# A change to a kernel

A Trainium2 kernel in raw Bass. Each change is traced through the code before it is run; then its result is given, and at the end why.

## The inputs

From the reference program:

~~~python
D_MODEL = 1024
BATCH = 1
SEQ = 256
DEPTH = 2
N_MIXERS = 2
N_CONV = (DEPTH + 1) // 2
N_ATTN = DEPTH // 2
CONV_WIDTH = 31
N_HEADS = 8
HEAD_DIM = D_MODEL // (2 * N_HEADS)
V_DIM = 2 * HEAD_DIM
Q_BLOCK = 128
NUM_BUCKETS = 32
MAX_EXACT = NUM_BUCKETS // 2
MAX_DISTANCE = 128
D_FF = int(math.ceil(8 * D_MODEL / 3 / 256) * 256)
PLE_DIM = 256
EPS = 1e-6
DEPTH_2 = 1
CHUNK = 64
SGU_BLOCK = 128
D_A = 1024
A_GROUPS = 8
A_GROUP_DIM = D_A // A_GROUPS
D_B = 1024
POOL_WINDOWS = (2, 4, 8, 16)
B_GROUPS = len(POOL_WINDOWS)
B_GROUP_DIM = D_B // B_GROUPS
D_C = 1024
CONV_WIDTH_2 = 3
N_BRANCH = 3
SPLIT_SIZES = (D_A, D_A, D_A, D_B, D_B, D_C, D_C, D_C, D_C, N_BRANCH * D_MODEL)
N_IN = sum(SPLIT_SIZES)
SPLIT_OFFSETS = tuple(int(o) for o in np.cumsum(SPLIT_SIZES)[:-1])
RMS_EPS = 1e-6
LN_EPS = 1e-5
_drawn_inputs = setup_inputs
def setup_inputs(seed=0):
    out = dict(first_inputs(seed))
    for name, value in second_inputs(seed + 1).items():
        if name != "x":
            out[name + "_2"] = value
    return out
def setup_inputs(seed=0):
    import zlib
    import numpy as np
    out = dict(_drawn_inputs(seed))
    spreads = {}
    factors = {'conv_b_pw1': 3.064,
     'conv_ln_b': 3.394,
     'attn_q_norm_g': 2.681,
     'attn_k_norm_g': 2.743,
     'attn_lambda_k2': 4.135,
     'ple_norm_g': 5.14,
     'sgu_ln_g_2': 8.0,
     'sgu_ln_b_2': 48.807,
     'sgu_b_2': 8.0,
     'pool_b_2': 8.0,
     'pool_scale_2': 3.62,
     'conv_b_2': 50.073,
     'attn_lambda_k1': 2.856}
    for name, (base, spread) in spreads.items():
        noise = np.random.default_rng([zlib.crc32(name.encode()), seed]).standard_normal(out[name].shape)
        drawn = base * np.exp(spread * noise) if base else spread * noise
        out[name] = __import__('jax').numpy.asarray(drawn.astype(out[name].dtype))
    for name, factor in factors.items():
        out[name] = (out[name] * factor).astype(out[name].dtype)
    return out
~~~

## The kernel

This version passes the check below. Parts that the changes do not touch are left out, as marked.

~~~python
import math
from contextlib import ExitStack
import numpy as np
import concourse.bass as bass
from concourse import mybir
F32 = mybir.dt.float32
F32R = mybir.dt.float32r
I32 = mybir.dt.int32
ALU = mybir.AluOpType
ACT = mybir.ActivationFunctionType
AX = mybir.AxisListType.X
P = 128
SEQ, D = 256, 1024
# ... lines 14 to 19 left out
HD = 64
# ... lines 21 to 26 left out
HALF = 2048
RAW, SPLIT = 4, 3
# ... lines 29 to 36 left out
G, NPIECE = {}, 0
for _name, _n in STREAM:
    G[_name] = NPIECE
    NPIECE += _n
# ... lines 41 to 44 left out
PCOL, PCOLS = {}, 0
# ... lines 46 to 58 left out
def build(nc, ws, x_tok, p_feat, par, rows, lam_rows, rel, onehot, sgu_w, pool_m, toep, u_scr, out):
    ctx = ExitStack()
    with ctx:
# ... lines 62 to 65 left out
        raw = sb("raw", [P, RAW, HALF])
        w_hi = sb("w_hi", [P, SPLIT, HALF], F32R)
        w_lo = sb("w_lo", [P, SPLIT, HALF], F32R)
# ... lines 69 to 73 left out
        prm = sb("prm", [P, PCOLS])
# ... lines 75 to 78 left out
        p_t1 = sb("p_t1", [P, 2, SEQ])
        lam_t = sb("lam_t", [P, 4, HD])
# ... lines 81 to 108 left out
        p_t0 = view(9456, 2, SEQ)
# ... lines 110 to 161 left out
        raw_loaded = [sem(f"raw_loaded{s}") for s in range(RAW)]
        hi_done, lo_done, w_used = sem("hi_done"), sem("lo_done"), sem("w_used")
# ... lines 164 to 167 left out
        def S(name):
            if name not in ev:
                ev[name] = sem(name)
            return ev[name]
        def lo_ready(eng, g):
            if g == 0:
                eng.wait_ge(S("first_lo_b"), 1)
            elif g in POOL_LO:
                eng.wait_ge(S("lo_pool"), POOL_LO.index(g) + 1)
            else:
                eng.wait_ge(lo_done, g - len([p for p in POOL_LO if p < g]))
        def staged(key):
            return stage_x[:, job_no[key], :] if key[0] == "x" else stage[:, job_no[key] % 2, :]
        def col(name, i=0, n=1):
            return prm[:, PCOL[name] + i:PCOL[name] + i + n]
        filled = {}
        jobs = {}
        job_no = {}
        block = ctx.enter_context(nc.Block())
        @block.sync
# ... lines 188 to 194 stand in the diff
                    sp.wait_ge(S("ld_u0"), 128)
                sp.dma_start(raw[:, g % RAW, :], ws[g]).then_inc(raw_loaded[g % RAW], 16)
            for n_ in range(2):
                sp.wait_ge(S("out_ready_0"), n_ + 1)
                sp.dma_start(out[0:P, n_ * 512:(n_ + 1) * 512], av[:, 0, n_ * 512:(n_ + 1) * 512]).then_inc(S("stored"), 16)
            sp.wait_ge(S("out_left"), 1)
            sp.dma_start(out[P:2 * P, 0:512], av[:, 1, 0:512]).then_inc(S("stored"), 16)
            sp.wait_ge(S("stored"), 64)
        def bcast(src, i, n=1):
            return bass.AP(src.tensor, i * D, [[0, P], [D, n], [1, D]]) if n > 1 else \
                bass.AP(src.tensor, i * D, [[0, P], [1, D]])
        @block.tensor
        def _(pe):
            released = [None] * 8
            frees = [0] * 8
            count = {"filled": 0, "gain": 0}
            def begin(b):
                if released[b]:
                    pe.wait_ge(*released[b])
            def end(key, b, ins, piece=None, release=None):
# ... lines 215 to 234 left out
            def token_chunk(key, g0, a_hi, a_lo, ready=None, between=None, release=None, hooks={}, at=0):
                for a in range(2):
                    lo_ready(pe, g0 + a)
                    s = (g0 + a) % SPLIT
                    for t in range(TT):
# ... lines 240 to 244 left out
                        for k in range(4):
                            c = slice(k * 512, (k + 1) * 512)
                            ins = mm3(banks[b][:, :], tok(a_hi, 4 * a + k, t), tok(a_lo, 4 * a + k, t),
                                      w_hi[:, s, c], w_lo[:, s, c], a == 0 and k == 0, a == 1 and k == 3)
# ... lines 249 to 252 left out
                        for step in hooks.get((a, t), ()):
                            step()
# ... lines 255 to 281 left out
            def projection_part(layer, g, b, t, n):
                begin(b)
                for k in range(2):
                    c = slice(k * D + n * 512, k * D + (n + 1) * 512)
                    ins = mm3(banks[b][:, :], tok(z_hi, KB - 2 + k, t), tok(z_lo, KB - 2 + k, t),
                              w_hi[:, g % SPLIT, c], w_lo[:, g % SPLIT, c], k == 0, k == 1)
# ... lines 288 to 296 left out
            def feature_piece(key, g, b, release=None, ready=None):
                lo_ready(pe, g)
                begin(b)
                for c in range(2):
                    for k in range(KB):
# ... lines 302 to 304 left out
                        ins = mm3(banks[b][:, c * SEQ:(c + 1) * SEQ], w_hi[:, g % SPLIT, w], w_lo[:, g % SPLIT, w],
# ... lines 306 to 311 left out
            def ffn(layer, m):
# ... lines 313 to 324 left out
                def down(q):
                    for a in range(2 if q < 5 else 1):
# ... lines 327 to 330 left out
                        for n in range(2):
                            for t in range(TT):
# ... lines 333 to 335 left out
                                for k in range(2):
                                    c = slice(k * D + n * 512, k * D + (n + 1) * 512)
                                    zk = (2 * i + k) % KB
                                    ins = mm3(banks[b][:, :], tok(z_hi, zk, t), tok(z_lo, zk, t),
                                              w_hi[:, g % SPLIT, c], w_lo[:, g % SPLIT, c],
# ... lines 341 to 348 left out
                        if q == 4 and a == 0:
                            hidden_job(GU - 1)
                for i in range(GU):
                    token_chunk(("gu", layer, i), g0 + gu_at(i), x_hi, x_lo, ready=ready_from(m) if i == 0 else None,
                                release=lambda t: (S("hidden"), 2 * (GU * layer + i) + t + 1),
                                between=(lambda: hidden_job(i - 1)) if i else None,
                                hooks=later(m, 1) if i == 0 else {})
                    if i >= 2 and i % 2 == 0:
                        down(i // 2 - 1)
                down(5)
            def ple(layer, m):
                g0 = G[f"ple{layer}"]
                token_chunk(("ple", layer, 0), g0, x_hi, x_lo, ready=ready_from(m), hooks=later(m, 1))
                token_chunk(("ple", layer, 1), g0 + 2, x_hi, x_lo, between=lambda: h_jobs(m + 1, 0))
            def keep_warm(times, b):
                begin(b)
                for _ in range(times):
                    pe.transpose(banks[b][:, 0:P], ident[:, :], ident[:, :])
            def keep_busy(times, b):
                begin(b)
# ... lines 369 to 375 stand in the diff
            pe.wait_ge(S("ld_bias"), 32)
            begin(4)
            end("bias", 4, pe.matmul(banks[4][0:HEADS, 0:384], rel_t[:, :], onehot_t[:, :], start=True, stop=True))
            keep_busy(5, 7)
            def first_piece():
                b = (0, 5)
                for n in range(2):
                    wait_job(("x", n, 0), ("x", n, 1))
                    pe.wait_ge(S(("first_lo_a", "first_lo_b")[n]), 1)
                    for c in range(2):
                        if n == 0:
                            begin(b[c])
                        for k in range(4 * n, 4 * n + 4):
                            w = slice(k * 256 + c * P, k * 256 + (c + 1) * P)
                            ins = mm3(banks[b[c]][:, 0:SEQ], w_hi[:, 0, w], w_lo[:, 0, w], x_hi[:, k, :], x_lo[:, k, :],
                                      k == 0, k == KB - 1)
                end(("pw1", 0), 0, ins, 0, (S("u"), 1))
                released[5] = (S("u"), 1)
            def pw1(f):
                q = PW_AT[f]
# ... lines 396 to 462 left out
            def by_feature(key, g0, release):
                for a in range(2):
                    lo_ready(pe, g0 + a)
                    s = (g0 + a) % SPLIT
                    for k in range(4):
                        z_ready(4 * a + k)
                        for t in range(TT):
# ... lines 470 to 472 left out
                            ins = mm3(banks[t][:, :], tok(z_hi, 4 * a + k, t), tok(z_lo, 4 * a + k, t),
                                      w_hi[:, s, c], w_lo[:, s, c], a == 0 and k == 0, a == 1 and k == 3)
# ... lines 475 to 483 left out
            def logits(hd):
                def go():
                    j, b0 = hd % 4, 4 + 2 * (hd % 2)
                    for c in range(2):
                        begin(b0 + c)
                        r = slice(c * HD, (c + 1) * HD)
                        pe.matmul(banks[b0 + c][:, 0:SEQ], q_f[r, j, P:SEQ], k_f[r, j, :], start=True, stop=True)
                        ins = pe.matmul(banks[b0 + c][:, SEQ:384], q_f[r, j, 0:P], k_f[r, j, 0:P], start=True, stop=True)
                        end(("lg", hd, c), b0 + c, ins, release=(S("lg_read"), 2 * hd + c + 1))
                return go
            def group_logits(hd):
                def go():
                    hg = hd // 4
                    wait_job(("qk", hg, 0, 0), ("qk", hg, 0, 1), ("qk", hg, 1, 0), ("qk", hg, 1, 1))
                    logits(hd)()
                return go
            def weights(hd):
                def go():
                    pe.wait_ge(S("w_mix"), hd + 1)
                    n = job_no[("w", hd)] = len(job_no)
                    b = 2 + n % 2
                    begin(b)
                    for k in range(3):
                        ins = pe.transpose(banks[b][:, k * P:(k + 1) * P], wt[:, hd % 2, k * P:(k + 1) * P], ident[:, :])
                    end(("tr", "w", hd), b, ins, release=(S("w_copied"), hd + 1))
                return go
            def values(pair):
                def go():
# ... lines 512 to 520 stand in the diff
                        pe.matmul(t1, w[:, P:2 * P], vv[:, 1, d], start=False, stop=True)
                        ins = pe.matmul(t0, w[:, 2 * P:3 * P], vv[:, 0, d], start=True, stop=True)
                    end(("pv", pair), b, ins)
                return go
            def qk_jobs(hg, i):
                def go():
                    for t in range(TT):
                        transpose_job(("qk", hg, i, t), qk_t[:, i, t, :], (S("qk_normed"), 4 * hg + 2 * i + t + 1), False)
                return go
            g = G["qkv"]
            token_chunk(("q", 0), g, x_hi, x_lo, ready=ready_from(2), hooks=later(2, 1))
            token_chunk(("k", 0), g + 2, x_hi, x_lo)
            token_chunk(("q", 1), g + 4, x_hi, x_lo,
                        hooks={(0, 1): [qk_jobs(0, 0)], (1, 0): [qk_jobs(0, 1)], (1, 1): [group_logits(0), logits(1)]})
            token_chunk(("k", 1), g + 6, x_hi, x_lo,
                        hooks={(0, 0): [logits(2)], (0, 1): [weights(0)], (1, 0): [logits(3)]})
            token_chunk(("v", 0), g + 8, x_hi, x_lo, release=lambda t: (S("v_copied"), t + 1),
                        hooks={(0, 0): [weights(1)], (0, 1): [qk_jobs(1, 0)], (1, 0): [weights(2)]})
# ... lines 539 to 545 stand in the diff
                    transpose_job(("o", n, t), oo[:, t, n * 512:(n + 1) * 512], (S("o_normed"), 2 * n + t + 1), False)
            projection(1, G["proj1"], (4, 5, 6, 7), between=lambda: o_jobs(0))
            def o_ready(a, t):
                wait_job(("o", a, t))
            token_chunk(("wo", 0), G["wo"], z_hi, z_lo, ready=o_ready, hooks={(0, 0): [lambda: o_jobs(1)]}, release=h_release(3, 0))
            token_chunk(("wo", 1), G["wo"] + 2, z_hi, z_lo, between=lambda: h_jobs(3, 0), release=h_release(3, 1))
            ffn(1, 3)
            ple(1, 4)
            for name in ("av", "au"):
                for n in range(2):
                    token_chunk((name, n), G[name] + 2 * n, x_hi, x_lo,
                                ready=ready_from(5) if name == "av" and n == 0 else None,
                                hooks=later(5, 1) if name == "av" and n == 0 else {})
            begin(4)
            pe.wait_ge(S("diag"), 2)
            for t in range(TT):
                ins = pe.matmul(banks[4][:, t * P:(t + 1) * P], ones[:, :], diag[:, t, :], start=True, stop=True)
            end("r_row", 4, ins)
            token_chunk(("az", 0), G["az"], x_hi, x_lo)
            pe.wait_ge(S("sgu_masked"), 1)
# ... lines 566 to 613 left out
            for n in range(2):
                for t in range(TT):
                    b = 4 * n + t
                    begin(b)
                    for w in (2 * n, 2 * n + 1):
                        for k in range(2):
                            c = slice((2 * w + k) * 256, (2 * w + k + 1) * 256)
                            ins = mm3(banks[b][:, (w % 2) * 256:(w % 2 + 1) * 256], tok(z_hi, 2 * w + k, t),
                                      tok(z_lo, 2 * w + k, t), w_hi[:, g % SPLIT, c], w_lo[:, g % SPLIT, c],
# ... lines 623 to 643 left out
        def take(eng, key):
            s, v, b, _ = filled[key]
            eng.wait_ge(s, v)
            return banks[b], bank_free[b]
        def freed(eng, key):
            eng.wait_ge(*filled[key][3])
        @block.gpsimd
        def _(pool):
            n = [0]
            def link(ins):
                n[0] += 1
                ins.then_inc(pool_step, 1)
                pool.wait_ge(pool_step, n[0])
            link(pool.memset(ident[:, :], 0.0))
            pool.affine_select(out=ident[:, :], in_=ident[:, :], compare_op=ALU.not_equal, fill=1.0, base=0,
                               pattern=[[-1, P]], channel_multiplier=1).then_inc(S("consts"), 1)
            pool.memset(ones[:, :], 1.0).then_inc(S("consts"), 1)
            pool.memset(inv_d, 1.0 / D).then_inc(S("consts"), 1)
            pool.memset(u_pad[:, :, TAPS - 1 + SEQ:PADDED], 0.0)
            pool.memset(u_pad[:, :, 0:TAPS - 1], 0.0).then_inc(S("consts"), 1)
# ... lines 664 to 670 stand in the diff
            def build_taps(i):
                at = PCOL["dw_q"] + ROUNDS * QUADS * i
                pool.tensor_tensor(taps_of[:, i, :, :, :].rearrange("p q j c -> p (q j) c"),
                                   lanes.unsqueeze(1).to_broadcast([P, ROUNDS * QUADS, LANE]),
                                   prm[:, at:at + ROUNDS * QUADS].unsqueeze(2).to_broadcast([P, ROUNDS * QUADS, LANE]),
                                   ALU.mult).then_inc(S("taps_built"), 1)
            def low(g):
                pool.wait_ge(hi_done, g + 1)
                pool.tensor_tensor(w_lo[:, g % SPLIT, :], raw[:, g % RAW, :], w_hi[:, g % SPLIT, :].bitcast(F32),
# ... lines 680 to 689 stand in the diff
            low(4)
            build_taps(0)
            low(5)
            build_taps(1)
            pool.wait_ge(S("p_hi"), 1)
            pool.tensor_tensor(z_lo[:, KB - 2:KB, :], p_t0, z_hi[:, KB - 2:KB, :].bitcast(F32), ALU.subtract) \
                .then_inc(S("p_split"), 1)
            pool.dma_start(row_b2, bcast(rows, 0)).then_inc(S("ld_b2"), 16)
            low(6)
            build_taps(2)
            low(7)
            build_taps(3)
            low(8)
            pool.wait_ge(S("conv"), 2)
            link(pool.tensor_tensor(y_part, y[:, 0, :], y[:, 1, :], ALU.add))
            pool.wait_ge(S("conv_pe"), 1)
            link(pool.tensor_tensor(y_part, y_part, y[:, 4, :], ALU.add))
            low(9)
            pool.wait_ge(S("conv"), 3)
            pool.tensor_tensor(y_part, y_part, y[:, 2, :], ALU.add).then_inc(S("y_part"), 1)
# ... lines 710 to 725 left out
            pool.dma_start(toep_t[:, :, 0:SEQ], bass.AP(toep.tensor, P - 1, [[383, P], [P * 384, HEADS], [1, SEQ]])) \
                .then_inc(S("ld_toep"), 16)
            pool.dma_start(toep_t[:, :, SEQ:384], bass.AP(toep.tensor, 2 * P - 1, [[383, P], [P * 384, HEADS], [1, P]])) \
# ... lines 729 to 739 left out
            for n_ in range(4):
                pool.wait_ge(S("qk_ss"), 2 * n_ + 2)
                c = slice(16 + 16 * (n_ % 2), 32 + 16 * (n_ % 2))
                link(pool.tensor_scalar(qk_v, st[:, c], 1.0 / HD, EPS, ALU.mult, ALU.add))
# ... lines 744 to 757 left out
            pool.wait_ge(S("lo_pool"), len(POOL_LO))
            pool.wait_ge(S("r_done"), 6)
            pool.memset(sgu_t[HD:P, :, 0:HD], 0.0).then_inc(S("sgu_masked"), 1)
            pool.wait_ge(S("h_done"), 24)
            pool.dma_start(pm, pool_m).then_inc(S("ld_pm"), 16)
            pool.wait_ge(S("sgu_ready"), 2)
            pool.dma_start(pool_row, bcast(rows, 3, 2)).then_inc(S("ld_pool"), 16)
            for t in range(TT):
                for q in range(2):
                    freed(pool, ("mixed", t, q))
            pool.dma_start(final_row, bcast(rows, 5)).then_inc(S("ld_final"), 16)
            for t in range(TT):
                pool.wait_ge(S("h_ss"), 25 + t)
                link(pool.tensor_scalar(st2[:, 58 + t:59 + t], st[:, t:t + 1], D * EPS, None, ALU.add))
            for t in range(TT):
                pool.wait_ge(S("h_ss"), 27 + t)
                link(pool.tensor_tensor(st[:, 8 + t:9 + t], st2[:, 58 + t:59 + t], st[:, 2 + t:3 + t], ALU.add))
                pool.tensor_tensor(st2[:, 12 + t:13 + t], st[:, 8 + t:9 + t], st2[:, 56:57], ALU.pow).then_inc(S("out_r"), 1)
        @block.scalar
        def _(act):
            fed = [0]
# ... lines 779 to 785 stand in the diff
                    fed[0] += 1
            def ahead(g):
                feed(g + SPLIT - 1)
            tables = [0]
            def table(func):
                c = 10 + tables[0]
                tables[0] += 1
                act.activation(st[:, c:c + 1], ident[:, 0:1], func)
            def split_hi(key, dst, k0, w):
                freed(act, ("tr",) + key)
                src = staged(key).rearrange("p (k c) -> p k c", k=4)
                act.activation(dst[:, k0:k0 + 4, w], src, ACT.Copy).then_inc(S("t_hi"), 1)
            def h_split(m, n):
                for t in range(TT):
                    split_hi((m, n, t), x_hi, 4 * n, slice(t * P, (t + 1) * P))
            def scaled_hi(m, n, t, gname):
                bank, _ = take(act, ("tr", m, n, t))
                for k in range(4):
                    ins = act.activation(x_hi[:, 4 * n + k, t * P:(t + 1) * P], bank[:, k * P:(k + 1) * P], ACT.Copy,
                                         scale=col(gname, 4 * n + k))
# ... lines 806 to 816 left out
            def plain_hi(key, dst, k0, w):
                bank, _ = take(act, ("tr",) + key)
                src = bank[:, :].rearrange("p (k c) -> p k c", k=4)
                act.activation(dst[:, k0:k0 + 4, w], src, ACT.Copy).then_inc(S("t_hi"), 1)
            def ffn(layer, m, gname):
                g0 = G[f"ffn{layer}"]
                def hidden_hi(i):
                    bank, _ = take(act, ("tr", "hid", layer, i))
                    k0 = (2 * i) % KB
                    act.activation(z_hi[:, k0:k0 + 2, :], bank[:, :].rearrange("p (k s) -> p k s", k=2),
                                   ACT.Copy).then_inc(S("t_hi"), 1)
# ... lines 828 to 857 left out
            def ple(layer, m):
                g0 = G[f"ple{layer}"]
                for n in range(2):
                    ahead(g0 + 2 * n)
                    if n:
                        h_split(m + 1, 0)
                        h_stats(m + 1, 0)
                    ahead(g0 + 2 * n + 1)
                    for t in range(TT):
                        bank, free = take(act, (("ple", layer, n), t))
                        if n == 0 and t == 0:
                            act.wait_ge(S("r_done"), m + 1)
                        if n:
                            act.wait_ge(S("gate_used"), 4 * layer + t + 1)
                        act.activation(gate_t[:, t, :], bank[:, :], ACT.Sigmoid,
                                       scale=st2[:, 2 * m + t:2 * m + t + 1]).then_inc(free, 1)
                h_stats(m + 1, 1)
                split_hi((m + 1, 1, 0), x_hi, 4, slice(0, P))
                feed(g0 + 6)
                split_hi((m + 1, 1, 1), x_hi, 4, slice(P, 2 * P))
            def p_split(layer):
                act.wait_ge(S(f"ld_p{layer}"), 16)
                act.activation(z_hi[:, KB - 2:KB, :], p_t1[:, :, :] if layer else p_t0, ACT.Copy).then_inc(S("p_hi"), 1)
            def proj_copy(layer):
                for t in range(TT):
# ... lines 883 to 889 stand in the diff
                act.wait_ge(S(f"ld_h{t}"), 16)
                act.activation(sq_x[:, t, :], h[:, t, :], ACT.Square, accum_out=st[:, 80 + t:81 + t]) \
                   .then_inc(S("x_ss"), 1)
# ... lines 893 to 908 stand in the diff
                if q >= 2:
                    act.wait_ge(S("u"), q - 1)
                src = bank[:, SEQ:2 * SEQ] if q else banks[5][:, 0:SEQ]
                act.activation(sig[:, q % 2, :], src, ACT.Sigmoid, bias=col("b_g", f)).then_inc(S("sig"), 1)
            def conv_out(f):
                bank, _ = take(act, ("conv", f))
                act.activation(y[:, f, :], bank[:, 0:SEQ], ACT.Identity, bias=col("dw_b", f)).then_inc(S("conv_pe"), 1)
            act.wait_ge(S("consts"), 4)
            def store(f):
                act.wait_ge(S("u"), PW_AT[f] + 1)
                act.dma_start(u_scr[f - CONV_PE], u_pad[:, slot[f], :]).then_inc(S("u_out"), 16)
            def spread(f):
                i = f - CONV_PE
                act.wait_ge(S("u_out"), 16 * (i + 1))
                if i >= 3:
                    take(act, ("conv", f - 3))
                for t0 in range(4):
                    act.dma_start(u_rows[i % 3][t0 * LANE:(t0 + 1) * LANE, :, :],
                                  bass.AP(u_scr.tensor, i * P * PADDED + t0, [[PADDED, LANE], [LANE * PADDED, QUADS], [1, SPREAD]])) \
                       .then_inc(S(f"ld_u{i % 3}"), 16)
# ... lines 929 to 961 left out
            for t, n_ in ((0, 0), (0, 1)):
                bank, free = take(act, ("proj", 0, t, n_))
                act.activation(pp[:, t, n_ * 512:(n_ + 1) * 512], bank[:, :], ACT.Copy).then_inc(free, 1)
            for i, (f0, f1) in enumerate(BLOCKS):
# ... lines 966 to 972 left out
                act.activation(z_hi[:, f0:f1, :], v_f[:, f0:f1, :], ACT.Copy).then_inc(S("v_hi"), 1)
            feed(G["pw2"] + 2)
            for t, n_ in ((1, 0), (1, 1)):
                bank, free = take(act, ("proj", 0, t, n_))
                act.activation(pp[:, t, n_ * 512:(n_ + 1) * 512], bank[:, :], ACT.Copy).then_inc(free, 1)
            ahead(G["pw2"] + 2)
            ahead(G["pw2"] + 3)
            h_split(0, 0)
            h_stats(0, 0)
            h_stats(0, 1)
            h_split(0, 1)
# ... lines 984 to 992 left out
            def qk_evac(hg, i, between=None):
                for t in range(TT):
# ... lines 995 to 999 left out
                    act.activation(qk_t[:, i, t, :], bank[:, :], ACT.Copy, scale=st2[:, 4 + t:5 + t]).then_inc(free, 1)
# ... lines 1001 to 1005 left out
            def qk_features(hg, i):
                for t in range(TT):
# ... lines 1008 to 1010 left out
                    act.activation((q_f, k_f)[i][:, :, t * P:(t + 1) * P],
                                   bank[:, :].rearrange("p (j s) -> p j s", j=4), ACT.Copy,
                                   scale=st[:, 92 + i:93 + i]).then_inc(free, 1)
            def exps(hd):
                act.wait_ge(S("lg_read"), 2 * hd + 2)
                v, c0 = lg[hd % 2], 4 * (hd % 2)
# ... lines 1017 to 1020 left out
            def weights(hd):
                bank, free = take(act, ("tr", "w", hd))
                act.activation(w_f[hd], bank[:, 0:384], ACT.Copy).then_inc(S("w_copied"), 1)
            def v_evac(hg, t):
                bank, free = take(act, (("v", hg), t))
                act.activation(vv[:, t, hg * 512:(hg + 1) * 512], bank[:, :], ACT.Copy, scale=st2[:, 4 + t:5 + t]) \
                   .then_inc(S("v_copied"), 1)
            def o_squares(pair):
                freed(act, ("pv", pair))
                for j in range(4):
                    t, hd, n_ = j // 2, 2 * pair + j % 2, 4 * pair + j
                    if n_ >= 2:
                        act.wait_ge(S("o_ss"), n_ - 1)
                    act.activation(sq_o[:, j % 2, :], oo[:, t, hd * P:(hd + 1) * P], ACT.Square,
                                   accum_out=st[:, 48 + 8 * (hd // 4) + 4 * t + hd % 4:
                                                49 + 8 * (hd // 4) + 4 * t + hd % 4]).then_inc(S("o_ss"), 1)
            def o_hi(n):
                for t in range(TT):
                    bank, _ = take(act, ("tr", "o", n, t))
                    act.activation(z_hi[:, 4 * n:4 * n + 4, t * P:(t + 1) * P], bank[:, :].rearrange("p (k c) -> p k c", k=4),
                                   ACT.Copy, scale=st[:, 95:96]).then_inc(S("t_hi"), 1)
# ... lines 1042 to 1052 left out
            weights(0)
# ... lines 1054 to 1056 left out
            weights(1)
# ... lines 1058 to 1062 left out
            weights(2)
# ... lines 1064 to 1067 left out
            weights(3)
# ... lines 1069 to 1071 left out
            weights(4)
            v_evac(1, 1)
            exps(7)
            weights(5)
            weights(6)
            o_squares(0)
            weights(7)
# ... lines 1079 to 1088 left out
            h_split(3, 0)
# ... lines 1090 to 1092 left out
            h_split(3, 1)
# ... lines 1094 to 1128 left out
            evac("bp", ACT.Copy, av, extra=lambda n, t: freed(act, ("mixed", 1, 1)))
            for n in range(2):
                if n:
                    for w in range(4):
                        bank, _ = take(act, ("pool", w))
                        act.activation(z_hi[:, 2 * w:2 * w + 2, :], bank[:, :].rearrange("p (k s) -> p k s", k=2),
                                       ACT.Copy).then_inc(S("t_hi"), 1)
# ... lines 1136 to 1158 left out
            for j in range(KB):
# ... lines 1160 to 1165 left out
                act.activation(c_h[:, s, :], bank[:, 0:SEQ], ACT.Copy).then_inc(S("c_hc"), 1)
# ... lines 1167 to 1170 left out
                act.activation(z_hi[:, j, :], c_f[:, s, :], ACT.Copy).then_inc(S("yc_hi"), 1)
# ... lines 1172 to 1184 left out
            ahead(NPIECE)
            h_stats(6, 0)
            def out_half(t, n_):
# ... lines 1188 to 1190 left out
                act.activation(av[:, t, c], av[:, t, c], ACT.Copy, scale=st2[:, 12 + t:13 + t]).then_inc(S(f"out_ready_{t}"), 1)
# ... lines 1192 to 1199 left out
        def _(dve):
            fed = [0]
# ... lines 1202 to 1206 left out
            def feed(to):
                while fed[0] <= min(to, NPIECE - 1):
                    g = fed[0]
                    fed[0] += 1
                    if g in POOL_LO:
                        continue
                    dve.wait_ge(hi_done, g + 1)
                    dve.tensor_tensor(w_lo[:, g % SPLIT, :], raw[:, g % RAW, :], w_hi[:, g % SPLIT, :].bitcast(F32),
                                      ALU.subtract).then_inc(lo_done, 1)
            def ahead(g):
                feed(g + SPLIT - 1)
            def rsqrt(src, v, yy, tmp, scale, eps, done, fill={}):
# ... lines 1219 to 1228 left out
                for j, step in enumerate(steps):
                    for i in range(len(src)):
                        if j:
                            dve.wait_ge(dve_step, at[i])
                        ins = step(i)
# ... lines 1234 to 1254 left out
            def split_lo(key, hi, lo, k0, w):
# ... lines 1256 to 1260 left out
                dve.tensor_tensor(lo[:, k0:k0 + 4, w], staged(key).rearrange("p (k c) -> p k c", k=4),
                                  hi[:, k0:k0 + 4, w].bitcast(F32), ALU.subtract).then_inc(S("x_split"), 1)
            def scaled_lo(m, n, t, gname):
# ... lines 1264 to 1267 left out
                for k in range(4):
                    w = slice(t * P, (t + 1) * P)
                    ins = dve.scalar_tensor_tensor(out=x_lo[:, 4 * n + k, w], in0=bank[:, k * P:(k + 1) * P],
                                                   scalar=col(gname, 4 * n + k), in1=x_hi[:, 4 * n + k, w].bitcast(F32),
                                                   op0=ALU.mult, op1=ALU.subtract)
                ins.then_inc(S("x_split"), 1)
            def h_split(m, n, gname):
                for t in range(TT):
                    gain_block((m, n, t), col(gname, 4 * n, 4))
                    if n and m in BY_TILE:
                        split_lo((m, n, t), x_hi, x_lo, 4 * n, slice(t * P, (t + 1) * P))
                for t in range(0 if n and m in BY_TILE else TT):
                    split_lo((m, n, t), x_hi, x_lo, 4 * n, slice(t * P, (t + 1) * P))
            def plain_lo(key, hi, lo, k0, w):
# ... lines 1282 to 1284 left out
                dve.tensor_tensor(lo[:, k0:k0 + 4, w], bank[:, :].rearrange("p (k c) -> p k c", k=4),
                                  hi[:, k0:k0 + 4, w].bitcast(F32), ALU.subtract).then_inc(free, 1)
            def ffn(layer, m, gname):
                g0 = G[f"ffn{layer}"]
                def hidden_lo(i):
# ... lines 1290 to 1293 left out
                    dve.tensor_tensor(z_lo[:, k0:k0 + 2, :], bank[:, :].rearrange("p (k s) -> p k s", k=2),
                                      z_hi[:, k0:k0 + 2, :].bitcast(F32), ALU.subtract).then_inc(free, 1)
# ... lines 1296 to 1328 left out
            def ple(layer, m, gname):
                g0 = G[f"ple{layer}"]
                for n in range(2):
                    ahead(g0 + 2 * n)
                    if n:
                        h_split(m + 1, 0, gname)
                    ahead(g0 + 2 * n + 1)
                    for t in range(TT):
                        freed(dve, (("ple", layer, n), t))
                        c = slice(n * 512, (n + 1) * 512)
                        dve.tensor_tensor(prod_t[:, t, :], gate_t[:, t, :], pp[:, t, c], ALU.mult).then_inc(S("gate_used"), 1)
                        dve.wait_ge(S("gate_used"), 4 * layer + 2 * n + t + 1)
                        dve.tensor_tensor(h[:, t, c], h[:, t, c], prod_t[:, t, :], ALU.add).then_inc(S("h_done"), 1)
                h_split(m + 1, 1, gname)
                feed(g0 + 6)
            def p_split(layer):
                dve.wait_ge(S("p_hi"), layer + 1)
                dve.tensor_tensor(z_lo[:, KB - 2:KB, :], p_t1[:, :, :] if layer else p_t0, z_hi[:, KB - 2:KB, :].bitcast(F32),
                                  ALU.subtract).then_inc(S("p_split"), 1)
            dve.wait_ge(S("consts"), 1)
            dve.tensor_reduce(lanes, ident[:, :].rearrange("p (s c) -> p c s", s=QUADS), AX, ALU.add).then_inc(S("lanes"), 1)
            dve.wait_ge(S("ld_par"), 16)
            dve.wait_ge(S("x_ss"), 2)
            dve.wait_ge(S("x_r"), 1)
# ... lines 1353 to 1361 stand in the diff
            for t in range(TT):
                gain_block(("x", 1, t), col("conv_g", 4, 4))
            for t in range(TT):
                split_lo(("x", 1, t), x_hi, x_lo, 4, slice(t * P, (t + 1) * P))
            feed(2)
            dve.wait_ge(S("consts"), 4)
            def gated(f):
                q = PW_AT[f]
                bank, free = take(dve, ("pw1", f))
                dve.wait_ge(S("sig"), q + 1)
                if f == CONV_PE + 3:
                    dve.wait_ge(S("u_out"), 16)
                dve.scalar_tensor_tensor(out=u_pad[:, slot[f], TAPS - 1:TAPS - 1 + SEQ], in0=bank[:, 0:SEQ], scalar=col("b_a", f),
                                         in1=sig[:, q % 2, :], op0=ALU.add, op1=ALU.mult).then_inc(S("u"), 1)
            def taps_on_vector(f, side):
                last = [0, 0]
                dve.wait_ge(S("u"), PW_AT[f] + 1)
                if f:
                    dve.wait_ge(S("conv"), f)
                sums = (banks[6][:, 0:SEQ], banks[6][:, SEQ:2 * SEQ])
# ... lines 1382 to 1411 left out
            for i in range(4):
                k = slice(2 * i, 2 * i + 2)
                dve.tensor_tensor(y[:, k, :], y[:, k, :], bank[:, 0:SEQ].unsqueeze(1).to_broadcast([P, 2, SEQ]),
                                  ALU.subtract).then_inc(S("centred"), 1)
# ... lines 1416 to 1431 left out
            def v_split(i):
# ... lines 1433 to 1435 left out
                dve.tensor_tensor(z_lo[:, k, :], v_f[:, k, :], z_hi[:, k, :].bitcast(F32), ALU.subtract) \
# ... lines 1437 to 1450 left out
            h_split(0, 0, "ffn_g0")
# ... lines 1452 to 1455 left out
            h_split(0, 1, "ffn_g0")
            ffn(0, 0, "ple_g0")
            dve.wait_ge(S("ld_lam"), 16)
            link(dve.tensor_tensor(lam_t[:, 0:4:2, :], lam_t[:, 0:4:2, :], lam_t[:, 1:4:2, :], ALU.mult))
            dve.tensor_reduce(st[:, 88:90], lam_t[:, 0:4:2, :], AX, ALU.add).then_inc(S("lam_sum"), 1)
            dve.tensor_scalar(st[:, 92:93], col("q_g"), HD ** -0.5, None, ALU.mult).then_inc(S("attn_small"), 1)
# ... lines 1462 to 1466 left out
            link(dve.tensor_tensor(st[:, 94:95], st[:, 91:92], st[:, 90:91], ALU.subtract))
# ... lines 1468 to 1470 left out
            def qk_sums(hg, i):
                for t in range(TT):
                    dve.wait_ge(S("qk_sq"), 4 * hg + 2 * i + t + 1)
                    c = 16 + 16 * i + 8 * t
                    dve.tensor_reduce(st[:, c:c + 8], sq_t[:, t, :].rearrange("p (g d) -> p g d", d=HD), AX, ALU.add) \
                       .then_inc(S("qk_ss"), 1)
            def qk_norm(hg, i):
                dve.wait_ge(S("qk_r"), 2 * hg + i + 1)
                for t in range(TT):
                    v = qk_t[:, i, t, :].rearrange("p (g d) -> p g d", d=HD)
                    c = 16 + 16 * i + 8 * t
                    dve.tensor_tensor(v, v, st2[:, c:c + 8].unsqueeze(2).to_broadcast([P, 8, HD]), ALU.mult) \
                       .then_inc(S("qk_normed"), 1)
            def masked(hd):
                v, c0 = lg[hd % 2], 64 + 4 * (hd % 2)
                if hd >= 2:
                    dve.wait_ge(S("w_mix"), hd - 1)
                for c in range(2):
                    bank, _ = take(dve, ("lg", hd, c))
                    for lo, w, k0, a in ((c * SEQ, SEQ, 0, 2 + c), (2 * SEQ + c * P, P, SEQ, c)):
                        ins = dve.tensor_tensor_reduce(v[:, lo:lo + w], bank[:, k0:k0 + w], toep_t[:, hd, k0:k0 + w],
                                                       -1.0, 3.0e38, ALU.add, ALU.min, st[:, c0 + a:c0 + a + 1])
                    ins.then_inc(S("lg_read"), 1)
            def mix(hd):
                dve.wait_ge(S("exps"), hd + 1)
                s, v, p = st[:, 72 + 4 * (hd % 2):76 + 4 * (hd % 2)], lg[hd % 2], hd % 2
                link(dve.reciprocal(rec[:, hd, :], s))
                link(dve.scalar_tensor_tensor(out=st2[:, 52 + 2 * p:54 + 2 * p], in0=rec[:, hd, 1:4:2], scalar=st[:, 94:95],
                                              in1=s[:, 0:4:2], op0=ALU.mult, op1=ALU.mult))
                if hd >= 2:
                    take(dve, ("tr", "w", hd - 2))
# ... lines 1502 to 1506 left out
            def o_evac(pair):
                bank, free = take(dve, ("pv", pair))
                dve.tensor_tensor(oo[:, :, 2 * pair * P:(2 * pair + 2) * P].rearrange("p t (h d) -> p t h d", h=2),
                                  bank[:, :].rearrange("p (t h d) -> p t h d", t=TT, h=2),
                                  rec[:, 2 * pair:2 * pair + 2, 0:4:2].rearrange("p h t -> p t h").unsqueeze(3)
# ... lines 1512 to 1518 left out
            def o_split(n_):
                for t in range(TT):
# ... lines 1521 to 1524 left out
                    dve.scalar_tensor_tensor(out=z_lo[:, k, c], in0=bank[:, :].rearrange("p (k c) -> p k c", k=4),
                                             scalar=st[:, 95:96], in1=z_hi[:, k, c].bitcast(F32), op0=ALU.mult,
                                             op1=ALU.subtract).then_inc(free, 1)
# ... lines 1528 to 1576 left out
            h_split(3, 0, "ffn_g1")
# ... lines 1578 to 1580 left out
            h_split(3, 1, "ffn_g1")
# ... lines 1582 to 1640 left out
            for w in range(4):
# ... lines 1642 to 1644 left out
                dve.tensor_tensor(z_lo[:, 2 * w:2 * w + 2, :], bank[:, :].rearrange("p (k s) -> p k s", k=2),
                                  z_hi[:, 2 * w:2 * w + 2, :].bitcast(F32), ALU.subtract).then_inc(free, 1)
# ... lines 1647 to 1685 left out
            for j in range(KB):
# ... lines 1687 to 1709 left out
                dve.tensor_tensor(z_lo[:, j, :], c_f[:, s, :], z_hi[:, j, :].bitcast(F32), ALU.subtract) \
# ... lines 1711 to 1749 left out
def kernel(**inputs):
# ... lines 1751 to 1753 left out
    ws = np.empty((NPIECE, P, HALF), np.float32)
# ... lines 1755 to 1758 left out
    def chunks(name, w):
        for i in range(w.shape[1] // 512):
            for k in range(2):
                ws[G[name] + 2 * i + k] = rows_cols(w, 4 * k, 4, slice(i * 512, (i + 1) * 512))
    pw1 = a["conv_w_pw1"][0]
    for q, f in enumerate(PW_ORDER):
        ws[G["pw1"] + q] = rows_cols(pw1, 0, KB, slice(f * P, (f + 1) * P), slice(D + f * P, D + (f + 1) * P))
    chunks("pw2", a["conv_w_pw2"][0])
    for l in range(2):
        ws[G[f"proj{l}"]] = rows_cols(a["ple_w_proj"][l], 0, 2, slice(0, D))
# ... lines 1769 to 1771 left out
        for i in range(GU):
            for k in range(2):
                ws[g0 + gu_at(i) + k] = rows_cols(both, 4 * k, 4, slice(i * 512, (i + 1) * 512))
            at = down_at(i // 2) + i % 2 if i < 10 else 32
            ws[g0 + at] = rows_cols(a["ffn_w_down"][l], 2 * i, 2, slice(0, D))
    qkv = a["attn_w_qkv"][0]
    order = [m * D + hg * 512 for m, hg in ((0, 0), (1, 0), (0, 1), (1, 1), (2, 0), (2, 1))]
    for i, c in enumerate(order):
        for k in range(2):
            ws[G["qkv"] + 2 * i + k] = rows_cols(qkv, 4 * k, 4, slice(c, c + 512))
# ... lines 1782 to 1785 left out
    for j in range(KB):
        for k, (one, two) in enumerate([(5, 7), (6, 8)]):
            ws[G["cc"] + 2 * j + k] = rows_cols(w_in, 0, KB, slice(one * D + j * P, one * D + (j + 1) * P),
                                                slice(two * D + j * P, two * D + (j + 1) * P))
    ws[G["poolw"]] = a["pool_w_2"][0].reshape(4, 2, P, 256).transpose(2, 0, 1, 3).reshape(P, HALF)
# ... lines 1791 to 1794 left out
    par = np.zeros((P, PCOLS), np.float32)
    def features(name, v):
        v = v.reshape(-1, P).T
        par[:, PCOL[name]:PCOL[name] + v.shape[1]] = v
# ... lines 1799 to 1814 left out
    par[:, PCOL["dw_w"]:PCOL["dw_w"] + KB * TAPS] =         a["conv_dw_w"][0].reshape(TAPS, KB, P).transpose(2, 1, 0).reshape(P, KB * TAPS)
    quads = np.zeros((4 * ROUNDS, D), np.float32)
    quads[0:TAPS] = a["conv_dw_w"][0]
    par[:, PCOL["dw_q"]:PCOL["dw_q"] + 4 * 32] = quads[:, CONV_PE * P:].reshape(ROUNDS, 4, 4, QUADS, LANE) \
        .transpose(1, 4, 2, 0, 3).reshape(P, 4 * 32)
    par[:, PCOL["c3_w"]:PCOL["c3_w"] + 24] = a["conv_w_2"][0].reshape(3, KB, P).transpose(2, 1, 0).reshape(P, 24)
    onehot, pool_m = constants()
    x = a["x"][0]
    arrays = {
        "ws": ws, "x_tok": x,
        "p_feat": a["p"][:, 0].transpose(0, 2, 1).reshape(2, 2, P, SEQ).transpose(0, 2, 1, 3),
        "par": par,
        "rows": np.concatenate([a["conv_b_pw2"], a["sgu_ln_g_2"], a["sgu_ln_b_2"], a["pool_b_2"], a["pool_scale_2"],
                                a["final_g_2"][None]]),
        "lam_rows": np.concatenate([a["attn_lambda_q1"], a["attn_lambda_k1"], a["attn_lambda_q2"],
# ... lines 1830 to 1841 left out
~~~

## The check

Each version is built for the chip and then run in the instruction-level simulator with its race detector on. The run must end, and the outputs must be finite and agree with the reference within bounds. A version can fail by a data race, a semaphore race, a deadlock, NaN or inf, wrong values, a read of memory that it has not written, or a refusal by the build. The simulator fills memory that was never written with NaN and refuses most reads of bytes that still belong to an earlier tile. The race detector takes semaphore waits and drains, with what follows from them, as order. Queue order serves between TensorE's matmuls and transposes, except in the row-tile case below; on another engine it does not order a compute instruction's write after an earlier compute instruction's read, whatever the distance. It also counts as data races, when nothing orders them, two engines on one PSUM bank and 32-partition quadrant, reads included; two matmuls from different row tiles of one tiling mode into one bank and quadrant; and two Pool instructions in which different Q7 cores both read or both write the same 16 partitions, the cores being counted from each operand's start partition. A wait on an engine's compute instruction covers its earlier compute instructions. Most reads of SBUF or PSUM bytes last written under another tensor's name are refused, padding included.

## Change 1, to the kernel above

~~~diff
--- before.py
+++ after.py
@@ -188,7 +188,10 @@
         def _(sp):
             for t in range(TT):
                 sp.dma_start(h[:, t, :], x_tok[t * P:(t + 1) * P, :]).then_inc(S(f"ld_h{t}"), 16)
-            for g in range(NPIECE):
+            sp.dma_start(prm[:, :], par).then_inc(S("ld_par"), 16)
+            for c in (slice(0, D), slice(D, HALF)):
+                sp.dma_start(raw[:, 0, c], ws[0][:, c]).then_inc(raw_loaded[0], 16)
+            for g in range(1, NPIECE):
                 if g >= RAW:
                     lo_ready(sp, g - RAW)
                 if g == HELD_PIECE:
@@ -369,7 +372,7 @@
                 for _ in range(times):
                     pe.matmul(banks[b][:, 0:P], ones[:, :], ident[:, :], start=True, stop=True)
             pe.wait_ge(S("consts"), 4)
-            keep_busy(23, 7)
+            keep_busy(19, 7)
             for n in range(2):
                 for t in range(TT):
                     transpose_job(("x", n, t), x_s[:, t, n * 512:(n + 1) * 512], (S(("x_scaled", "x_scaled_1")[t]), 1), True)
@@ -512,9 +515,9 @@
                     b = pair % 2
                     begin(b)
                     pe.wait_ge(S("v_copied"), 2 * (pair // 2) + 2)
-                    pe.wait_ge(S("w_copied"), 2 * pair + 2)
                     for i in range(2):
                         hd = 2 * pair + i
+                        pe.wait_ge(S("w_copied"), hd + 1)
                         w, d = w_f[hd], slice(hd * P, (hd + 1) * P)
                         t0, t1 = banks[b][:, i * P:(i + 1) * P], banks[b][:, (2 + i) * P:(3 + i) * P]
                         pe.matmul(t1, w[:, 0:P], vv[:, 0, d], start=True, stop=False)
@@ -539,7 +542,7 @@
             token_chunk(("v", 1), g + 10, x_hi, x_lo, release=lambda t: (S("v_copied"), t + 3),
                         hooks={(0, 0): [qk_jobs(1, 1)], (0, 1): [group_logits(4), logits(5)],
                                (1, 0): [weights(3), logits(6)], (1, 1): [weights(4), logits(7)]})
-            for step in (values(0), weights(5), weights(6), values(1), weights(7), values(2), values(3)):
+            for step in (values(0), weights(5), values(1), weights(6), values(2), weights(7), values(3)):
                 step()
             def o_jobs(n):
                 for t in range(TT):
@@ -664,7 +667,6 @@
             link(pool.memset(st2[:, 56:58], -0.5))
             pool.dma_start(rel_t[:, :], rel).then_inc(S("ld_bias"), 16)
             pool.dma_start(onehot_t[:, :], onehot).then_inc(S("ld_bias"), 16)
-            pool.dma_start(lam_t[:, :, :], bass.AP(lam_rows.tensor, 0, [[0, P], [HD, 4], [1, HD]])).then_inc(S("ld_lam"), 16)
             pool.wait_ge(S("x_ss"), 2)
             link(pool.tensor_scalar(st2[:, 60:62], st[:, 80:82], 1.0 / D, EPS, ALU.mult, ALU.add))
             pool.tensor_tensor(st2[:, 48:50], st2[:, 60:62], st2[:, 56:58], ALU.pow).then_inc(S("x_r"), 1)
@@ -680,10 +682,13 @@
                                    ALU.subtract).then_inc(S("lo_pool"), 1)
             pool.wait_ge(S("ld_par"), 16)
             pool.wait_ge(S("lanes"), 1)
-            pool.wait_ge(S("first_lo_a"), 1)
+            pool.wait_ge(S("first_hi"), 1)
+            pool.tensor_tensor(w_lo[:, 0, 0:D], raw[:, 0, 0:D], w_hi[:, 0, 0:D].bitcast(F32), ALU.subtract) \
+                .then_inc(S("first_lo_a"), 1)
             pool.wait_ge(hi_done, 1)
             pool.tensor_tensor(w_lo[:, 0, D:HALF], raw[:, 0, D:HALF], w_hi[:, 0, D:HALF].bitcast(F32), ALU.subtract) \
                 .then_inc(S("first_lo_b"), 1)
+            pool.dma_start(lam_t[:, :, :], bass.AP(lam_rows.tensor, 0, [[0, P], [HD, 4], [1, HD]])).then_inc(S("ld_lam"), 16)
             pool.wait_ge(lo_done, 1)
             low(2)
             low(3)
@@ -779,7 +784,7 @@
             def feed(to):
                 while fed[0] <= min(to, NPIECE - 1):
                     g = fed[0]
-                    act.wait_ge(raw_loaded[g % RAW], 16 * (g // RAW + 1))
+                    act.wait_ge(raw_loaded[g % RAW], 16 * (g // RAW + (1 if g % RAW else 2)))
                     if g >= SPLIT:
                         act.wait_ge(w_used, g - SPLIT + 1)
                     act.activation(w_hi[:, g % SPLIT, :], raw[:, g % RAW, :], ACT.Copy).then_inc(hi_done, 1)
@@ -883,7 +888,6 @@
                     for n in range(2):
                         bank, free = take(act, ("proj", layer, t, n))
                         act.activation(pp[:, t, n * 512:(n + 1) * 512], bank[:, :], ACT.Copy).then_inc(free, 1)
-            act.dma_start(prm[:, :], par).then_inc(S("ld_par"), 16)
             act.wait_ge(S("consts"), 1)
             table(ACT.Sigmoid)
             for t in range(TT):
@@ -893,16 +897,15 @@
             act.wait_ge(S("ld_par"), 16)
             act.wait_ge(S("x_r"), 1)
             act.activation(x_s[:, 0, :], h[:, 0, :], ACT.Copy, scale=st2[:, 48:49]).then_inc(S("x_scaled"), 1)
-            act.dma_start(p_t0, p_feat[0]).then_inc(S("ld_p0"), 16)
-            act.dma_start(p_t1[:, :, :], p_feat[1]).then_inc(S("ld_p1"), 16)
             act.wait_ge(raw_loaded[0], 16)
             act.activation(w_hi[:, 0, 0:D], raw[:, 0, 0:D], ACT.Copy).then_inc(S("first_hi"), 1)
             h_split("x", 0)
             act.activation(w_hi[:, 0, D:HALF], raw[:, 0, D:HALF], ACT.Copy).then_inc(hi_done, 1)
             fed[0] = 1
-            feed(1)
             h_split("x", 1)
             feed(2)
+            act.dma_start(p_t0, p_feat[0]).then_inc(S("ld_p0"), 16)
+            act.dma_start(p_t1[:, :, :], p_feat[1]).then_inc(S("ld_p1"), 16)
             def sigmoid(f):
                 q = PW_AT[f]
                 bank, _ = take(act, ("pw1", f))
@@ -1353,9 +1356,6 @@
             dve.tensor_scalar(x_s[:, 1, :], h[:, 1, :], st2[:, 49:50], None, ALU.mult).then_inc(S("x_scaled_1"), 1)
             for t in range(TT):
                 gain_block(("x", 0, t), col("conv_g", 0, 4))
-            dve.wait_ge(S("first_hi"), 1)
-            dve.tensor_tensor(w_lo[:, 0, 0:D], raw[:, 0, 0:D], w_hi[:, 0, 0:D].bitcast(F32), ALU.subtract) \
-                .then_inc(S("first_lo_a"), 1)
             fed[0] = 1
             for t in range(TT):
                 split_lo(("x", 0, t), x_hi, x_lo, 0, slice(t * P, (t + 1) * P))
~~~

### Trace

1. Hunks in order.
- SP: `prm` load moves to SP. Piece 0 becomes two DMAs, columns 0:1024 and 1024:2048 of `raw[:, 0]`, each adding 16 to `raw_loaded[0]`. The loop starts at 1.
- PE: `keep_busy` goes from 23 to 19 on bank 7.
- PE `values`: one `w_copied` wait per head.
- PE: the order of the `values`/`weights` steps changes (banks 0/1 and 2/3).
- Pool: the `lam_t` DMA moves after `first_lo_b`. The first half of `w_lo` slot 0 moves from the vector engine to Pool.
- ACT `feed`: the threshold for slot 0 becomes `16 * (g // RAW + 2)`.
- ACT: `prm` load removed, the `p_t0`/`p_t1` loads moved later, `feed(1)` removed.
- DVE: the `first_hi` wait and the first-half subtract are removed.

2. Semaphore arithmetic of `raw_loaded[0]`. Piece 0 brings 32. Pieces 4, 8 and 12 bring 48, 64 and 80. `feed` for g = 4 waits 16·(1+2) = 48, and for g = 8 waits 64. For g = 5, slot 1 holds one piece already, so it waits 32. These totals are right. `fed[0] = 1` skips g = 0, so piece 0 depends on its hand-written waits alone.

3. Does piece 0's first half wait for its own DMA? ACT has `act.wait_ge(raw_loaded[0], 16)` and then reads `raw[:, 0, 0:D]`. SP issues both halves back to back with no wait between, so both can be in flight on that semaphore. The Trainium skill's DMA page says a DMA's 16 is made of separate engine completions, and that two in-flight DMAs sharing a semaphore can fill a wait meant for the first. Being on one queue is no completion order. Sixteen can therefore come from a mixture of both halves. This wait is weak; whether the detector treats same-queue increments as interchangeable is not shown.

4. Does piece 0's second half wait for its DMA? The ACT lines in full are: `act.wait_ge(raw_loaded[0], 16)`, the activation of `0:D` into `w_hi` with `first_hi`, `h_split("x", 0)`, then `act.activation(w_hi[:, 0, D:HALF], raw[:, 0, D:HALF], ACT.Copy).then_inc(hi_done, 1)`. With both loads complete the semaphore is 32, yet nothing here asks for 32. Before the change one DMA filled all 2048 columns, so 16 covered both reads; now 16 can cover at most one DMA's worth.

5. Could `h_split("x", 0)` supply that order? It calls `split_hi` for t = 0 and 1, each doing `freed(act, ("tr",) + key)` and reading `stage_x`. Those wait on the vector engine's `gain_block` evacuation of PE transposes of `x_s`. That chain starts from `h` (loaded on `ld_h0`/`ld_h1`), `x_r` and `prm` (`ld_par`). None of these semaphores is raised by the second half-load, and `ld_par` belongs to an earlier SP DMA, which implies nothing about later ones. The chain gives time, but no ordering edge.

6. Does any other engine pass on a wait of 32? Pool waits `first_hi` (raised by the ACT read of half one), then `hi_done >= 1`, raised by the unguarded read itself. SP first waits for slot 0 at g = 4 through `lo_ready(sp, 0)`, meaning `first_lo_b`, later still. The first wait on slot 0 above 16 is the 48 in `feed` at g = 4. So the DMA write of `raw[:, 0, 1024:2048]`, 4096 bytes per partition, and the ACT read of it stand unordered. Pool's read of the same columns inherits the fault.

7. Is the moved Pool subtract itself ordered? It waits `first_hi`, reads `raw`/`w_hi` columns 0:1024 and writes `w_lo` with `first_lo_a`. PE waits `first_lo_a` for n = 0 and `first_lo_b` for n = 1. Both Pool subtracts cover partitions from 0, so core k writes the same 16 partitions each time. The vector engine's `fed[0] = 1` still skips piece 0. SP's reuse of raw slot 0 waits `first_lo_b`, and a wait on an engine's compute instruction covers its earlier compute instructions, so the first Pool read is covered as well.

8. Does moving `prm`, `p_t0` or `lam_t` lose a wait? `prm` still raises `ld_par` to 16, and ACT, Pool and DVE wait for it. `p_split` waits `ld_p0`/`ld_p1` at 16. DVE waits `ld_lam` at 16 before touching `lam_t`. Pool reaches its `lam_t` DMA after `first_lo_b`, with no dependence on attention. The lines saying what shares `p_t0`'s view are left out; a later load there shows no new conflict.

9. Do the reordered attention steps deadlock? `values(0)` needs `w_copied` 2, `values(1)` needs 4, `values(2)` needs 6 and `values(3)` needs 8. Transposes of heads 0 to 4 precede `values(0)`; head 5 precedes `values(1)`, head 6 `values(1)`'s successor `values(2)`, head 7 `values(3)`. ACT does `weights(5)`, `weights(6)`, `o_squares(0)`, `weights(7)`; `o_squares(0)` needs `pv` 0 evacuated, and PE issued that first. The weight banks still alternate, since no other transpose job enters between. The vector engine's placing of `o_evac` against `mix` is left out, so this closes on the printed lines only.

10. Per-head waits: for pair 0, hd = 0 waits 1 and hd = 1 waits 2, each before that head's `w_f` is read. `keep_busy(19, 7)` only repeats a legal matmul fewer times.

11. Weighing. The step 4 fault holds on every schedule: no wait orders the second half's load before its read, even if the transposes make the bytes arrive early. The shared 16 of step 3 comes earlier in program order and could be reported as a semaphore race, but that depends on how same-queue DMA increments are treated. A refused read of unwritten memory is possible only if the load is really late, and the detector should speak first. The forecast is a data race on `raw[:, 0, D:HALF]`, with a semaphore race as the nearest alternative.

Verdict before the run: it fails with a data race (chance of passing: 4 in 100).

### Result

The version failed with a semaphore race.

~~~text
SemaphoreRace: Activation (I-6513) waits for semaphore $100 raw_loaded0 >= 16, which can be met by SP (I-55) (incremented it to 16) and also by SP (I-56) (incremented it to 32): on hardware the wait may pass after either.
~~~

## Trying a fix

Step 3 found it: `raw_loaded0 >= 16` on Activation can be met by either half-load, I-55 or I-56. Each half needs its own count, and the second ACT read a wait of its own, which also mends step 4. Waiting 32 would couple the halves again.

~~~diff
--- before.py
+++ after.py
@@ -190,6 +190,6 @@
                 sp.dma_start(h[:, t, :], x_tok[t * P:(t + 1) * P, :]).then_inc(S(f"ld_h{t}"), 16)
             sp.dma_start(prm[:, :], par).then_inc(S("ld_par"), 16)
-            for c in (slice(0, D), slice(D, HALF)):
-                sp.dma_start(raw[:, 0, c], ws[0][:, c]).then_inc(raw_loaded[0], 16)
+            sp.dma_start(raw[:, 0, 0:D], ws[0][:, 0:D]).then_inc(S("first_raw"), 16)
+            sp.dma_start(raw[:, 0, D:HALF], ws[0][:, D:HALF]).then_inc(raw_loaded[0], 16)
             for g in range(1, NPIECE):
                 if g >= RAW:
@@ -785,5 +785,5 @@
                 while fed[0] <= min(to, NPIECE - 1):
                     g = fed[0]
-                    act.wait_ge(raw_loaded[g % RAW], 16 * (g // RAW + (1 if g % RAW else 2)))
+                    act.wait_ge(raw_loaded[g % RAW], 16 * (g // RAW + 1))
                     if g >= SPLIT:
                         act.wait_ge(w_used, g - SPLIT + 1)
@@ -898,7 +898,8 @@
             act.wait_ge(S("x_r"), 1)
             act.activation(x_s[:, 0, :], h[:, 0, :], ACT.Copy, scale=st2[:, 48:49]).then_inc(S("x_scaled"), 1)
-            act.wait_ge(raw_loaded[0], 16)
+            act.wait_ge(S("first_raw"), 16)
             act.activation(w_hi[:, 0, 0:D], raw[:, 0, 0:D], ACT.Copy).then_inc(S("first_hi"), 1)
             h_split("x", 0)
+            act.wait_ge(raw_loaded[0], 16)
             act.activation(w_hi[:, 0, D:HALF], raw[:, 0, D:HALF], ACT.Copy).then_inc(hi_done, 1)
             fed[0] = 1
~~~

Each half now has one DMA behind its wait of 16. Piece 4 raises `raw_loaded[0]` to 32 only after `first_lo_b`, which follows the second ACT wait, and `feed` asks 32 for it. One semaphore more is used. The remaining risk lies in the moved `p_t0` load and the reordered attention steps, whose partners are partly left out and which the first failure may have hidden. Chance of passing: 84 in 100.

The patched version passed the check.

The pass confirms that separate counts end the ambiguity and that the rest of the change holds under this check; the patched version was not run on a chip. The patch cures both this fault and the unguarded second-half read of step 4, keeps the split load and adds no order beyond each half's own. No run tested the added second wait or the attention hunk alone.

## Why change 1 failed

Where a wait counts DMA increments, an increment that it did not count must be ordered after the wait or after the increments that the wait counted. The second half-load's increment is ordered after neither, since one queue does not order two DMAs' completions. Before the change a single DMA filled all of piece 0, so 16 had one source and covered both reads.

A chip would be exposed too: the Trainium skill's DMA page reports stale data on trn2 from such sharing. Stale weights in this kernel: not run.

The trace in hindsight. Step 3 found the reported fault but stopped at "whether the detector treats same-queue increments as interchangeable is not shown". The DMA page it cited had settled that queue order is no completion order, and that settles whether the wait is ambiguous. Step 11 noted that this wait comes earlier in program order, yet it forecast the fault that did not depend on the question left open, and so named the wrong kind of failure.

Steps 4 to 6 name a second fault, which is real in the printed lines but was not reported by the run.

To carry over. When one DMA is split into several that are in flight together, check for each wait below the full total that every increment it does not count is ordered after the wait or after the increments it counts, and that every read of a part is ordered after that part's own load.
